# A change to a kernel

A Trainium2 kernel in raw Bass. Each change is traced through the code before it is run; then its result is given, and at the end why.

## The inputs

From the reference program:

~~~python
D_MODEL = 2048
BATCH = 1
SEQ = 512
DEPTH = 1
DEC_BATCH = 8
DEC_SEQ = 8
PAST_LEN = 4096
PAGE_SIZE = 128
N_META = 16
MIX_WIDTH = D_MODEL
GDN_HEAD_DIM = 128
GDN_HEADS = (MIX_WIDTH // 2) // GDN_HEAD_DIM
GDN_KEY_W = GDN_HEADS * GDN_HEAD_DIM
GDN_VAL_W = GDN_HEADS * GDN_HEAD_DIM
HG_HEAD_DIM = 128
HG_EXPAND = 128
HG_HEADS = (MIX_WIDTH - GDN_VAL_W) // HG_HEAD_DIM
HG_KEY_W = HG_HEADS * HG_EXPAND
HG_VAL_W = HG_HEADS * HG_HEAD_DIM
CONV_W = 4
CHUNK = 64
D_FF = 4 * D_MODEL
EPS = 1e-6
SPLIT_SIZES = (GDN_KEY_W, GDN_KEY_W, GDN_VAL_W, GDN_VAL_W, GDN_HEADS, GDN_HEADS,
               HG_KEY_W, HG_KEY_W, HG_VAL_W, HG_VAL_W)
N_IN = 2 * GDN_KEY_W + 2 * GDN_VAL_W + 2 * GDN_HEADS + 2 * HG_KEY_W + 2 * HG_VAL_W
kernel_name = "hymba_gdn_hgrn2_decoder_step"
_drawn_inputs = setup_inputs
def setup_inputs(seed: int = 0) -> dict:
    key = jax.random.key(seed)
    ks = jax.random.split(key, 20)
    f32 = jnp.float32
    nrm = lambda k, shape, s: jax.random.normal(k, shape, f32) * s
    dt = jnp.exp(jax.random.uniform(ks[9], (DEPTH, GDN_HEADS), f32)
                 * (math.log(0.1) - math.log(0.001)) + math.log(0.001))
    return {
        "x_prompt": nrm(ks[0], (BATCH, SEQ, D_MODEL), 1.0),
        "x_sample": nrm(ks[1], (DEC_BATCH, DEC_SEQ, D_MODEL), 1.0),
        "state_gdn_conv": nrm(ks[2], (DEPTH, DEC_BATCH, CONV_W - 1, 3 * GDN_KEY_W), 1.0),
        "state_gdn": nrm(ks[3], (DEPTH, DEC_BATCH, GDN_HEADS, GDN_HEAD_DIM, GDN_HEAD_DIM), 0.1),
        "state_hgrn": nrm(ks[4], (DEPTH, DEC_BATCH, HG_HEADS, HG_EXPAND, HG_HEAD_DIM), 0.5),
        "meta_tokens": nrm(ks[5], (N_META, D_MODEL), 1.0),
        "norm1_w": 1.0 + nrm(ks[6], (DEPTH, D_MODEL), 0.02),
        "w_in": nrm(ks[7], (DEPTH, D_MODEL, N_IN), D_MODEL ** -0.5),
        "conv_w": nrm(ks[8], (DEPTH, CONV_W, 3 * GDN_KEY_W), 0.5),
        "a_log": jnp.log(jax.random.uniform(ks[10], (DEPTH, GDN_HEADS), f32, 1.0, 16.0)),
        "dt_bias": dt + jnp.log(-jnp.expm1(-dt)),
        "gdn_norm_w": 1.0 + nrm(ks[11], (DEPTH, GDN_HEAD_DIM), 0.02),
        "hgrn_lb": nrm(ks[12], (DEPTH, HG_KEY_W), 0.1),
        "hgrn_norm_w": 1.0 + nrm(ks[13], (DEPTH, HG_HEAD_DIM), 0.02),
        "w_out": nrm(ks[14], (DEPTH, MIX_WIDTH, D_MODEL), MIX_WIDTH ** -0.5),
        "norm2_w": 1.0 + nrm(ks[15], (DEPTH, D_MODEL), 0.02),
        "w_up": nrm(ks[16], (DEPTH, D_MODEL, D_FF), D_MODEL ** -0.5),
        "w_down": nrm(ks[17], (DEPTH, D_FF, D_MODEL), D_FF ** -0.5),
        "final_norm_w": 1.0 + nrm(ks[18], (D_MODEL,), 0.02),
    }
def setup_inputs(seed=0):
    import zlib
    import numpy as np
    out = dict(_drawn_inputs(seed))
    spreads = {}
    factors = {'gdn_norm_w': 6.81, 'hgrn_norm_w': 6.804, 'norm2_w': 3.26, 'final_norm_w': 2.834}
    for name, (base, spread) in spreads.items():
        noise = np.random.default_rng([zlib.crc32(name.encode()), seed]).standard_normal(out[name].shape)
        drawn = base * np.exp(spread * noise) if base else spread * noise
        out[name] = __import__('jax').numpy.asarray(drawn.astype(out[name].dtype))
    for name, factor in factors.items():
        out[name] = (out[name] * factor).astype(out[name].dtype)
    return out
~~~

## The kernel

This version passes the check below. Parts that the changes do not touch are left out, as marked.

~~~python
from contextlib import ExitStack
import concourse.bass as bass
from concourse import mybir
F32 = mybir.dt.float32
F32R = mybir.dt.float32r
U8 = mybir.dt.uint8
ALU = mybir.AluOpType
ACT = mybir.ActivationFunctionType
AX = mybir.AxisListType
P = 128
D = 2048
KT = D // P
SB, ST = 8, 8
NS, NM, NP_ = SB * ST, 16, 512
T0 = NS + NM
N = T0 + NP_
HALF = N // 2
NW = 5
HEADS = 8
# ... lines 20 to 23 left out
TAPS = 4
PRE = TAPS - 1
USEQ = PRE + ST
UP0 = SB * USEQ
UW = UP0 + PRE + NM + NP_
CW = UW - PRE
UK = 8
# ... lines 31 to 33 left out
LEVELS = [1, 2, 4, 8, 16, 32, 64]
TN = N - NM
TH = TN // 2
KP = KT // 2
FORMS = 7
UP_PAIRS = DFF // P // 2
CHUNKS = UP_PAIRS // KP
PAIRS = UP_PAIRS + CHUNKS * KP
# ... lines 42 to 47 left out
MIX_GROUPS = [(0, 4), (4, 7), (8, 12), (12, 15)]
# ... lines 49 to 53 left out
EARLY = 8
# ... lines 55 to 84 left out
def w0(c):
# ... lines 86 to 92 stand in the diff
        eng.wait_ge(steps.sem, h * steps.n + i)
# ... lines 94 to 96 left out
        self.sem, self.names, self.n = sem, list(names), len(names)
        self.next = 0
        assert len(set(self.names)) == self.n
    def done(self, ins, name):
        assert self.names[self.next % self.n] == name, (self.names[self.next % self.n], name)
        self.next += 1
        ins.then_inc(self.sem, 1)
    def wait(self, eng, name, h):
        eng.wait_ge(self.sem, h * self.n + (self.names.index(name) + 1))
def spread(stages, first, last):
    n = len(stages)
# ... lines 108 to 116 stand in the diff
START_PE = ["conv_rows", "vec_rows"] + [f"turn{k}" for k in range(KT)] + ["rstd", "cols"]
# ... lines 118 to 139 stand in the diff
def hymba_kernel(nc, io):
    ctx = ExitStack()
    with ctx:
        def sb(name, shape, dt=F32, stack=ctx):
            return stack.enter_context(nc.sbuf_tensor(name, shape, dt))
        def sem(name):
# ... lines 146 to 151 stand in the diff
            y = sb("y", [P, NW, D], stack=s)
# ... lines 153 to 159 left out
        ident = sb("ident", [P, P])
        ones = sb("ones", [P, P])
# ... lines 162 to 178 left out
        with ExitStack() as s:
            tmp = sb("tmp", [P, 12200], stack=s)
# ... lines 181 to 188 stand in the diff
            b_rows = sb("b_rows", [16, N], stack=s)
            b_col = sb("b_col", [P, NW, 16], stack=s)
            e_col = sb("e_col", [P, NW, 16], stack=s)
            lb = sb("lb", [P, HEADS], stack=s)
# ... lines 193 to 206 stand in the diff
        def at(*shape):
# ... lines 208 to 216 left out
        qkv = at(3, N)
        rs = at(2, N)
        aT, qkd, xl, tm, tT = (at(NW, P) for _ in range(5))
        pc = at(NW, 64)
        vbt = at(4, P)
        kdt = at(NW, P)
        r0T, r, vn = at(P), at(P), at(P)
        sc = at(2, P)
        decay = tm
# ... lines 226 to 235 stand in the diff
        hvx = at(SB + 1, P)
        heb, hkd, h_arg, hkk, hqe = (at(N) for _ in range(5))
        hqq = at(HALF)
        hvt, hkdt, ha, hsc = (at(NW, P) for _ in range(4))
# ... lines 240 to 262 left out
                stage = sb("stage", [P, FORMS + 1, TH], stack=s2)
# ... lines 264 to 282 left out
        mx = ctx.enter_context(nc.psum_tensor("mx", [P, 4, 512], F32))
# ... lines 284 to 298 left out
            return first_sum if p == 0 and n < 3 else w_sum[:, 0 if n == 1 else 1]
# ... lines 300 to 305 stand in the diff
        s_unit = sem("unit_done")
# ... lines 307 to 312 left out
        s_hist = sem("history_loaded")
        s_hist_out = sem("history_stored")
# ... lines 315 to 357 left out
        gpe, gact, gdve, gpool = (Steps(sem("gdn_pe"), GDN_PE), Steps(sem("gdn_act"), GDN_ACT),
                                  Steps(sem("gdn_dve"), GDN_DVE), Steps(sem("gdn_pool"), GDN_POOL))
        hpe, hact, hdve = (Steps(sem("hg_pe"), HG_PE), Steps(sem("hg_act"), HG_ACT), Steps(sem("hg_dve"), HG_DVE))
# ... lines 361 to 364 left out
        cpe, cact, cdve = (Steps(sem("start_pe"), START_PE), Steps(sem("start_act"), START_ACT),
                           Steps(sem("start_dve"), START_DVE))
# ... lines 367 to 374 left out
        def _(sp):
# ... lines 376 to 505 left out
            for c in range(NW):
                rows = NS if c == 0 else P
# ... lines 508 to 514 left out
        def _(pool):
            step = [0]
            def built(ins):
                step[0] += 1
                ins.then_inc(s_mask, 1)
                pool.wait_ge(s_mask, step[0])
            def keep(ap, pattern, base, mult, op=ALU.is_ge, fill=0.0):
                built(pool.affine_select(out=ap, in_=ap, compare_op=op, fill=fill, base=base, pattern=pattern,
                                         channel_multiplier=mult))
            cw = io["conv_w"][0].rearrange("w (t p) -> (w t) p", p=P)
            pool.dma_start(conv_rows[:, :], cw).then_inc(s_small, 16)
            pool.dma_start(vec_rows[0:KT, :], io["norm1_w"][0].rearrange("(k p) -> k p", p=P)).then_inc(s_small, 16)
            pool.dma_start(vec_rows[KT:2 * KT, :], io["norm2_w"][0].rearrange("(k p) -> k p", p=P)).then_inc(s_small, 16)
            pool.dma_start(vec_rows[2 * KT:2 * KT + HEADS, :],
                           io["hgrn_lb"][0].rearrange("(k p) -> k p", p=P)).then_inc(s_small, 16)
            pool.dma_start(vec_rows[2 * KT + HEADS:2 * KT + HEADS + 1, :], io["gdn_norm_w"]).then_inc(s_small, 16)
            pool.dma_start(vec_rows[2 * KT + HEADS + 1:2 * KT + HEADS + 2, :], io["hgrn_norm_w"]).then_inc(s_small, 16)
            pool.dma_start(vec_rows[2 * KT + HEADS + 2:VEC_ROWS, :],
                           io["final_norm_w"].rearrange("(k p) -> k p", p=P)).then_inc(s_small, 16)
            built(pool.memset(ident[:, :], 0.0))
            keep(ident[:, :], [[-1, P]], 0, 1, ALU.not_equal, 1.0)
            built(pool.memset(ones[:, :], 1.0))
# ... lines 537 to 555 stand in the diff
            built(pool.memset(run[:, T0:N].rearrange("p (c t) -> p c t", c=4)[:, :, 0:1], 0.0))
# ... lines 557 to 569 left out
            for i, b in enumerate(LEVELS):
                right = masks[:, i, :].rearrange("p (n t b) -> p n t b", t=2, b=b)[:, :, 1, :]
# ... lines 572 to 593 left out
            def mixed(h, base):
                return (mix_dram[:, base + h, :] if isinstance(h, int)
# ... lines 596 to 602 stand in the diff
                else:
                    pool.wait_ge(s_spill[1], 32)
                settle(pool, pool_spare[:, 0:2], gset, "in", h)
                pool.dma_start(state[:, :, :], state_of("state_gdn", h)).then_inc(s_gst, 16)
# ... lines 607 to 610 left out
                pool.dma_start(hstate[:, :, :], state_of("state_hgrn", h)).then_inc(s_hst, 16)
# ... lines 612 to 619 stand in the diff
                        if not first:
                            gpe.wait(pool, "p64", h - 1)
# ... lines 622 to 628 left out
                pool.dma_start(state_of("gdn_sample", h), state[:, :, :]).then_inc(s_gst_out, 16)
# ... lines 630 to 637 left out
            def hg_side(h):
# ... lines 639 to 644 left out
                hdve.wait(pool, f"sc_{NW - 1}", h)
                settle(pool, pool_spare[:, 2:4], hset, "sc", h)
                pool.dma_start(state1_of("hgrn_prompt", h), hsc[:, NW - 1, :]).then_inc(s_hsc_out, 16)
                hdve.wait(pool, "y", h)
# ... lines 649 to 651 left out
                hdve.wait(pool, "sb", h)
                settle(pool, pool_spare[:, 2:4], hset, "sb", h)
# ... lines 654 to 659 stand in the diff
                gdn_in(h, False)
# ... lines 661 to 702 left out
        def win(ap, c, n=P):
            return ap[:, w0(c):w0(c) + n]
        def halves(ap):
            return ap[:, 0:N].rearrange("p (a n) -> p a n", a=2)
        def prompt(ap):
            return ap[:, T0:N].rearrange("p (c t) -> p c t", c=4)
        def level(ap, b):
            lo = 0 if b < 8 else NS if b == 8 else T0
            return ap[:, lo:N].rearrange("p (n t b) -> p n t b", t=2, b=b)
# ... lines 712 to 714 left out
        def ctok(c):
            return 0 if c == 0 else (T0 + P * (c - 1)) // 2
        def bank(i, a, n, rows=P):
            return mx[0:rows, i, a:a + n]
        def wins(i, n=NW, w=P):
            return mxf[:, 512 * i:512 * i + n * w].rearrange("p (c t) -> p c t", c=n)
        def sums(i):
            return mx[:, i:i + 2, 0:HALF]
        def pick(ap, h):
            return ap[:, h:h + 1] if isinstance(h, int) else ap[:, bass.ds(h, 1)]
        @block.tensor
        def _(pe):
# ... lines 727 to 786 left out
            def small_cols():
                cdve.wait(pe, "b", 0)
                cact.wait(pe, "e_exp", 0)
# ... lines 790 to 800 left out
# ... lines 801 to 812 stand in the diff
                    if not first:
                        hact.wait(pe, "oln", h - 1)
# ... lines 815 to 831 stand in the diff
                    gpe.done(ins, "scores")
# ... lines 833 to 835 left out
                elif stage == "turn_k":
# ... lines 837 to 846 stand in the diff
                    gpe.done(pe.transpose(bank(1, P, P), r0T, ident[:, :]), "turn_r0")
# ... lines 848 to 851 left out
                elif stage[0] == "p" and stage != "p64":
# ... lines 853 to 860 left out
                    for c in t_levels(b):
                        left = tm[:, c, :].rearrange("p (n t b) -> p n t b", t=2, b=b)[:, :, 0, :]
# ... lines 863 to 891 left out
                elif stage == "vn0":
                    W(gact, "t32")
                    W(gdve, "tt64")
# ... lines 895 to 905 stand in the diff
                    gpe.done(ins, "st0")
# ... lines 907 to 914 left out
                elif stage[:2] == "st":
                    c = int(stage[3:])
                    W(gact, f"vn_{c}")
# ... lines 918 to 923 stand in the diff
# ... lines 924 to 926 left out
            def hg(stage, h, next_first):
# ... lines 928 to 933 left out
                elif stage == "turn_v":
                    gact.wait(pe, "oln", h)
# ... lines 936 to 953 left out
# ... lines 954 to 963 stand in the diff
                    W(hact, "eb")
# ... lines 965 to 982 left out
            def conv_in(h, first):
# ... lines 984 to 992 stand in the diff
# ... lines 993 to 1020 left out
            def out_tile(q):
                m, vs = (q, [q]) if q < 2 * EARLY else (q - EARLY, [2 * (q - EARLY), 2 * (q - EARLY) + 1])
                k0 = UK if EARLY <= q < 2 * EARLY else 0
# ... lines 1024 to 1125 left out
        def _(act):
# ... lines 1127 to 1143 left out
            def dump(n):
                q, c = n // NW, n % NW
                rows = T0 if c == 0 else P
# ... lines 1147 to 1166 left out
            def small():
# ... lines 1168 to 1174 left out
                cdve.wait(act, "clamp", 0)
                cact.done(A(bag1, bag1, ACT.Ln, bias=1.0), "b_ln")
                cact.wait(act, "b_ln", 0)
# ... lines 1178 to 1180 left out
                cact.wait(act, "s_exp", 0)
# ... lines 1182 to 1184 left out
            def gdn(stage, h, first):
# ... lines 1186 to 1195 stand in the diff
                    done(A(gate, conv, ACT.Exp, scale=-1.0), "exp")
                    W(gdve, "clamp")
# ... lines 1198 to 1226 stand in the diff
                elif stage == "t1":
# ... lines 1228 to 1236 left out
                elif stage[0] == "t" and stage[1:].isdigit():
                    W(gpe, stage)
                    c0 = 0 if int(stage[1:]) <= 8 else 1
                    done(A(tT[:, c0:, :], wins(2, NW - c0), ACT.Copy), stage)
                elif stage == "vn0":
                    W(gpe, "vn0")
# ... lines 1243 to 1249 stand in the diff
                    done(A(vn, bank(1, P * (c - 1), P), ACT.Copy), stage)
                elif stage[:2] == "st":
                    c = int(stage[3:])
                    W(gpe, f"o_{c}")
# ... lines 1254 to 1268 stand in the diff
                done = hact.done
# ... lines 1270 to 1300 left out
                elif stage == "o":
                    W(hpe, "o0")
# ... lines 1303 to 1308 stand in the diff
                    W(hpe, "out")
# ... lines 1310 to 1312 left out
            def split_hi(n):
                k = K_ORDER[n]
                if k in (7, 15):
                    src = go if k == 7 else ho
                    (gdve if k == 7 else hdve).wait(act, "y", HEADS - 1)
                    A(h_hi[:, k, 0:NS], src[:, 0:NS], ACT.Copy)
                    A(h_hi[:, k, NS:TN], src[:, T0:N], ACT.Copy).then_inc(s_k_hi, 1)
                else:
                    g = [i for i, (k0, k1) in enumerate(MIX_GROUPS) if k0 <= k < k1][0]
                    act.wait_ge(s_mixin[g], 32)
                    A(h_hi[:, k, 0:TN], h_lo[:, k, 0:TN].bitcast(F32), ACT.Copy).then_inc(s_k_hi, 1)
            def head(h, first):
                for j in range(16):
                    hi_at(h, 16, 3 + j)
                    if j < 8:
                        for st, pos in HG_STAGES.items():
                            if pos // UK == j and not first:
# ... lines 1330 to 1335 stand in the diff
                                if st == "out" and h == HEADS - 1:
# ... lines 1337 to 1350 left out
            def square(m):
# ... lines 1352 to 1538 left out
        def _(dve):
            dve.memset(dve_spare[:, :], 0.0)
            TT, TS, STT = dve.tensor_tensor, dve.tensor_scalar, dve.scalar_tensor_tensor
# ... lines 1542 to 1613 left out
                cdve.done(dve.tensor_copy(e_col[:, :, :], bank(1, 0, 16 * NW).rearrange("p (c n) -> p c n", c=NW)), "cols")
# ... lines 1615 to 1625 left out
            def convolve(j, h):
                o = conv[:, j, :]
                for t in range(TAPS):
# ... lines 1629 to 1633 left out
                    if t == 0:
                        dve.wait_ge(s_evac, h * 8 + (2 + j))
                        gdve.wait(dve, "conv_in", h)
# ... lines 1637 to 1644 left out
            def gdn(stage, h, first):
                W = lambda steps, name: steps.wait(dve, name, h)
                done = gdve.done
# ... lines 1648 to 1655 stand in the diff
                    done(TS(gze, gze, BIG, None, ALU.min), "zclamp")
# ... lines 1657 to 1660 left out
                    done(TT(qkv[:, :, NS:N], conv[:, :, UP0:CW], gate[:, :, UP0:CW], ALU.mult), "qkv")
# ... lines 1662 to 1686 stand in the diff
                    done(TT(aT, wins(0), decay, ALU.mult), "at")
# ... lines 1688 to 1692 left out
                elif stage == "turn_k":
                    W(gpe, "turn_k")
                    e = e_col[:, :, h + HEADS:h + HEADS + 1] if isinstance(h, int) else e_col[:, :, bass.ds(h + HEADS, 1)]
# ... lines 1696 to 1702 stand in the diff
                    W(gpe, stage)
                    c0 = 0 if b <= 8 else 1
                    left = tm[:, c0:, :].rearrange("p c (n t b) -> p (c n) t b", t=2, b=b)[:, :, 0, :]
# ... lines 1706 to 1711 left out
                elif stage == "vn0":
                    W(gact, "vn0")
                    W(gpe, "scores")
# ... lines 1715 to 1723 stand in the diff
                    if not first:
                        dve.wait_ge(s_gsc_out, h * 16)
                    done(dve.tensor_copy(sc[:, 0, :], bank(2, 0, P)), "sc_0")
# ... lines 1727 to 1737 left out
                elif stage == "out":
# ... lines 1739 to 1742 left out
                    done(TT(go, go, gz[:, :], ALU.mult), "y")
# ... lines 1744 to 1753 stand in the diff
                o = level(h_arg, b)
                hact.wait(dve, f"e{b}", h)
# ... lines 1756 to 1762 stand in the diff
                b = LEVELS[i]
                W = lambda steps, name: steps.wait(dve, name, h)
# ... lines 1765 to 1770 stand in the diff
                    dve.copy_predicated(ha[NS:T0, 0, NS + 8:T0], pmask[NS:T0, i, m0:m0 + 8],
                                        mx[NS:T0, i % 2, m0:m0 + 8])
                right = ha[:, c0:, :].rearrange("p c (n t b) -> p (c n) t b", t=2, b=b)[:, :, 1, :]
# ... lines 1774 to 1776 left out
            def hg(stage, h, nxt):
# ... lines 1778 to 1814 left out
                    done(dve.tensor_copy(hkdt, wins(2)), "kdt")
# ... lines 1816 to 1818 left out
                    done(dve.tensor_copy(hsc[:, 0, :], bank(0, 0, P)), "sc_0")
# ... lines 1820 to 1847 left out
                elif stage == "out":
# ... lines 1849 to 1852 left out
# ... lines 1853 to 1871 stand in the diff
                h = h_hi[:, k, 0:TN].bitcast(F32)
                if k in (7, 15):
                    src = go if k == 7 else ho
                    TT(h_lo[:, k, 0:NS], src[:, 0:NS], h[:, 0:NS], ALU.subtract)
                    TT(h_lo[:, k, NS:TN], src[:, T0:N], h[:, NS:TN], ALU.subtract).then_inc(s_k_lo, 1)
                else:
                    TT(h_lo[:, k, 0:TN], h_lo[:, k, 0:TN].bitcast(F32), h, ALU.subtract).then_inc(s_k_lo, 1)
# ... lines 1879 to 2178 left out
    arrays, io = {}, {}
# ... lines 2180 to 2182 left out
        io[name] = nc.dram_tensor(f"in_{name}", a.shape, mybir.dt.from_np(a.dtype), kind="ExternalInput").ap()
    for name, shape in _OUTS:
        io[name] = nc.dram_tensor(f"out_{name}", shape, F32, kind="ExternalOutput").ap()
# ... lines 2186 to 2188 left out
~~~

## The check

Each version is built for the chip and then run in the instruction-level simulator with its race detector on. The run must end, and the outputs must be finite and agree with the reference within bounds. A version can fail by a data race, a semaphore race, a deadlock, NaN or inf, wrong values, a read of memory that it has not written, or a refusal by the build. The simulator fills memory that was never written with NaN and refuses most reads of bytes that still belong to an earlier tile.

## Change 1, to the kernel above

~~~diff
--- before.py
+++ after.py
@@ -86,7 +86,7 @@
     return 0 if c == 0 else T0 + P * (c - 1)
 def wn(c):
     return T0 if c == 0 else P
-MASK_STEPS = 5 + 1 + 2 + 2 + 4 + 5 + 4 + 1 + len(LEVELS) * (3 + NW) + NW
+MASK_STEPS = 5 + 2 + 4 + 5 + 4 + 1 + len(LEVELS) * (3 + NW) + NW
 def settle(eng, spare, steps, name, h):
     i = steps.names.index(name)
     if i or not isinstance(h, int) or h:
@@ -108,9 +108,10 @@
     return {s: first + (i * (last - first)) // max(n - 1, 1) for i, s in enumerate(stages)}
 INV = [b for b in LEVELS if b > 1]
 T_STEPS = [f"{s}{b}" for b in INV[:-1] for s in ("p", "tp", "t")]
-GDN_STAGES = {"gates": 0, "norms": 14, "rows": 15, "scores": 20, "turn_v": 21, "turn_k": 22, "ws0": 23, "turn_r0": 24,
+GDN_STAGES = {"gates": 0, "conv_out": 4, "norms": 14, "rows": 15, "scores": 18, "turn_v": 19, "turn_k": 20, "ws0": 21,
+              "turn_r0": 22,
               **spread(["t1"] + T_STEPS + ["p64", "tp64", "vn0", "st0"]
-                       + [f"{s}_{c}" for c in range(1, NW) for s in ("ws", "vn", "st")], 25, 57),
+                       + [f"{s}_{c}" for c in range(1, NW) for s in ("ws", "vn", "st")], 23, 57),
               "out": 61}
 HG_STAGES = {"gates": 0, "conv_in": 5, "gates_b": 8, "turn_v": 10, "turn_k": 18, "stw": 20, "diag": 22,
              **spread([f"l{b}" for b in LEVELS] + ["o", "out", "st0"], 24, 58)}
@@ -118,22 +119,22 @@
 START_ACT = ["ln", "exp", "a", "lb", "b_exp", "b_ln", "b_sig", "s_exp", "s_ln", "e_exp"]
 START_DVE = ["params", "ssq0"] + [f"x{k}" for k in range(KT)] + ["ssum", "diag", "rstd", "lb0", "lb1", "lb2", "lb3",
              "one_lb", "dt", "clamp", "abs", "soft", "g", "b", "e_arg", "cols"]
-GDN_PE = (["conv_in", "conv_out", "norms", "rows", "scores", "turn_v", "turn_k", "ws0", "turn_r0", "t1"] + T_STEPS
+GDN_PE = (["conv_in", "conv_out", "norms", "scores", "turn_v", "turn_k", "ws0", "turn_r0", "t1"] + T_STEPS
           + ["p64", "tp64", "vn0", "o0", "st0"] + [f"{s}_{c}" for c in range(1, NW) for s in ("ws", "vn", "st", "o")]
           + ["out"])
-GDN_ACT = (["conv_out", "exp", "ln", "sig", "zexp", "zln", "zsig", "square", "rln", "rexp", "brow", "eb", "decay",
-            "vt", "r0", "t1"] + [f"{s}{b}" for b in INV[:-1] for s in ("p", "t")] + ["p64", "vn0", "o0"]
+GDN_ACT = (["exp", "ln", "sig", "conv_out", "zexp", "zln", "zsig", "decay", "square", "eb", "rln", "rexp", "vt", "o0s",
+            "r0", "t1"] + [f"{s}{b}" for b in INV[:-1] for s in ("p", "t")] + ["p64", "vn0", "o0"]
            + [f"{s}_{c}" for c in range(1, NW) for s in ("vn", "o")] + ["osq", "oln", "oexp"])
-GDN_DVE = (["conv_in", "conv_0", "conv_1", "conv_2", "last", "sel", "clamp", "zclamp", "qkv", "zs", "qn", "kn", "kb",
-            "vb", "diff", "keb", "qe", "dm", "at", "qkd", "tt0", "tt1", "kd", "r0"] + [f"t{b}" for b in INV[:-1]]
-           + ["tt64", "vx", "sb_scale", "sb", "sc_0"] + [f"{s}_{c}" for c in range(1, NW) for s in ("r", "sc")]
+GDN_DVE = (["conv_in", "conv_0", "conv_1", "conv_2", "last", "diff", "clamp", "zclamp", "qkv", "zs", "dm", "vb", "kn",
+            "kb", "qn", "keb", "qe", "at", "qkd", "tt0", "tt1", "kd", "r0"] + [f"t{b}" for b in INV[:-1]]
+           + ["tt64", "vx", "sb_scale", "o0", "sb", "sc_0"] + [f"{s}_{c}" for c in range(1, NW) for s in ("r", "sc")]
            + ["y1", "y"])
 GDN_POOL = [f"x{b}" for b in INV]
 HG_PE = ["turn_v", "turn_k", "stw", "diag"] + [f"l{b}" for b in LEVELS] + ["o0", "o", "out", "st0"]
 HG_ACT = (["exp", "zexp", "ln", "lnlb", "sig", "zln", "zsig", "eb", "kdexp", "vt"] + [f"e{b}" for b in LEVELS]
           + ["o0", "o", "osq", "oln", "oexp"])
 LEVEL_DVE = [s for i, b in enumerate(LEVELS[1:]) for s in ([f"a{LEVELS[i]}", f"q{b}", f"kk{b}"] + ([f"arg{2 * b}"] if b < 64 else []))]
-HG_DVE = (["clamp", "zclamp", "g", "b", "k0", "k", "kdarg", "kd", "arg1", "vx", "kdt", "q1", "kk1", "arg2", "sc_0"]
+HG_DVE = (["clamp", "zclamp", "g", "b", "k0", "k", "kdarg", "kd", "arg1", "vx", "kdt", "q1", "arg2", "sc_0"]
           + [f"sc_{c}" for c in range(1, NW)] + ["diag", "qe", "zs"] + LEVEL_DVE + ["a64"]
           + ["y1", "y", "sb_scale", "sb"])
 HG_POOL = ["zero"]
@@ -146,6 +147,7 @@
             return ctx.enter_context(nc.semaphore(name))
         xT_dram = nc.dram_tensor("xT_scratch", [D, N], F32, kind="Internal").ap().rearrange("(k p) n -> p k n", p=P)
         mix_dram = nc.dram_tensor("mix_scratch", [D, N], F32, kind="Internal").ap().rearrange("(k p) n -> p k n", p=P)
+        rows_dram = nc.dram_tensor("rows_scratch", [2, HEADS, N], F32, kind="Internal").ap()
         u_dram = nc.dram_tensor("u_forms", [UP_PAIRS, FORMS + 1, P, TH], F32, kind="Internal").ap()
         x1_dram = nc.dram_tensor("x1_scratch", [KP, P, 4, TH], F32, kind="Internal").ap()
         with ExitStack() as s:
@@ -181,8 +183,8 @@
             u = sb("u", [P, 3, UW], stack=s)
             gz = sb("gz", [P, N], stack=s)
             hq, hf, hv, hz, ho = (sb(n, [P, N], stack=s) for n in ("hq", "hf", "hv", "hz", "ho"))
-            last = sb("last", [P, 3, (SB + 1) * PRE], stack=s)
-            hist_out = sb("hist_out", [(SB + 1) * PRE, 3, P], stack=s)
+            last = sb("last", [P, (SB + 1) * PRE, 3], stack=s)
+            hist_out = sb("hist_out", [3 * (SB + 1) * PRE, P], stack=s)
             state = sb("state", [P, SB, P], stack=s)
             hstate = sb("hstate", [P, SB, P], stack=s)
             beta_rows = sb("beta_rows", [16, N], stack=s)
@@ -193,14 +195,13 @@
             one_lb = sb("one_lb", [P, HEADS], stack=s)
             lb_tmp = sb("lb_tmp", [P, 2, HEADS], stack=s)
             conv_w = sb("conv_w_t", [P, TAPS, 3, HEADS], stack=s)
-            hist_in = sb("hist_in", [P, 3, P], stack=s)
+            hist_in = sb("hist_in", [3 * SB * PRE, P], stack=s)
             masks = sb("masks", [P, len(LEVELS), P], stack=s)
             pmask = sb("pmask", [P, len(LEVELS), NW * 64], U8, stack=s)
             imask = sb("imask", [P, NW, P], U8, stack=s)
             causal = sb("causal", [P, NW, P], stack=s)
             seq_rows = sb("seq_rows", [P, SB + 1], stack=s)
             run = sb("run", [P, N], stack=s)
-            one_hot = sb("one_hot", [16, 16], stack=s)
             dt_bias = sb("dt_bias_c", [16, 1], stack=s)
             a_exp = sb("a_exp", [16, 1], stack=s)
         top = [0]
@@ -226,10 +227,11 @@
         gze = xl.rearrange("p a b -> p (a b)")[:, 0:N]
         conv_f = conv.rearrange("p a b -> p (a b)")
         gate_f = gate.rearrange("p a b -> p (a b)")
-        b_row, eb, qe = (conv_f[:, i * N:i * N + N] for i in range(3))
+        eb, qe = (conv_f[:, i * N:i * N + N] for i in range(1, 3))
+        qe_keb = tmp[:, 2 * N:2 * N + 2 * 3 * CW].rearrange("p (a n) -> p a n", a=2)
         kb, vb, keb = (gate_f[:, i * N:i * N + N] for i in range(3))
         vx = gate_f[:, 0:(SB + 1) * P].rearrange("p (a b) -> p a b", a=SB + 1)
-        sel = [tT.rearrange("p a b -> p (a b)")[0:16, 0:N], kdt.rearrange("p a b -> p (a b)")[0:16, 0:N]]
+        beta_row, b_row = (t.rearrange("p a b -> p (a b)")[:, 0:N] for t in (kdt, tT))
         go = qkv[:, 0, :]
         top[0] = 3 * CW
         hl, hb, hk = (at(N) for _ in range(3))
@@ -300,6 +302,8 @@
         s_x = [sem(f"x_loaded{i}") for i in range(4)]
         s_small = sem("small_loaded")
         s_rates = sem("rates_loaded")
+        s_rows_out = sem("gate_rows_stored")
+        s_rows = sem("head_rows_loaded")
         s_w = [sem(f"weights_loaded{i}") for i in range(RAW)]
         s_hi = sem("weights_hi")
         s_lo = sem("weights_lo")
@@ -537,19 +541,16 @@
             built(pool.memset(eps[:, :], EPS))
             built(pool.memset(pool_spare[:, :], 0.0))
             assert step[0] == 5
-            hist = io["state_gdn_conv"][0].rearrange("b j n -> (b j) n").rearrange("r (t n) -> r t n", t=3)
-            hist_s = io["conv_sample"][0].rearrange("b j n -> (b j) n").rearrange("r (t n) -> r t n", t=3)
-            hist_p = io["conv_prompt"][0].rearrange("b j n -> (b j) n").rearrange("r (t n) -> r t n", t=3)
+            hist = io["state_gdn_conv"][0].rearrange("b j (t n) -> (b j t) n", t=3)
+            hist_s = io["conv_sample"][0].rearrange("b j (t n) -> (b j t) n", t=3)
+            hist_p = io["conv_prompt"][0].rearrange("b j (t n) -> (b j t) n", t=3)
             def cols(ap, h):
-                return ap[:, :, h * P:h * P + P] if isinstance(h, int) else ap[:, :, bass.ds(h * P, P)]
-            built(pool.memset(hist_in[:, :, :], 0.0))
-            pool.dma_start(hist_in[0:SB * PRE, :, :], cols(hist, 0)).then_inc(s_hist, 16)
+                return ap[:, h * P:h * P + P]
+            pool.dma_start(hist_in[:, :], cols(hist, 0)).then_inc(s_hist, 16)
             built(pool.memset(dt_bias[:, :], 0.0))
             built(pool.memset(a_exp[:, :], 0.0))
             pool.dma_start(dt_bias[HEADS:16, :], io["dt_bias"].rearrange("a n -> n a")).then_inc(s_rates, 16)
             pool.dma_start(a_exp[HEADS:16, :], io["a_log"].rearrange("a n -> n a")).then_inc(s_rates, 16)
-            built(pool.memset(one_hot[:, :], 0.0))
-            keep(one_hot[:, :], [[-1, 16]], 0, 1, ALU.not_equal, 1.0)
             built(pool.memset(run[:, :], 1.0))
             built(pool.memset(seq(run)[:, :, 0:1], 0.0))
             built(pool.memset(run[:, NS:NS + 1], 0.0))
@@ -596,7 +597,7 @@
                         else mix_dram[:, bass.ds(h + base, 1), :].rearrange("p k n -> p (k n)"))
             def hist_load(h):
                 gpe.wait(pool, "conv_in", h)
-                pool.dma_start(hist_in[0:SB * PRE, :, :], cols(hist, h + 1)).then_inc(s_hist, 16)
+                pool.dma_start(hist_in[:, :], cols(hist, h + 1)).then_inc(s_hist, 16)
             def gdn_in(h, first):
                 if not first:
                     pool.wait_ge(s_gst_out, h * 16)
@@ -612,8 +613,8 @@
             def gdn_side(h, first):
                 gact.wait(pool, "conv_out", h)
                 settle(pool, pool_spare[:, 0:2], gset, "hist_out", h)
-                pool.dma_start(cols(hist_s, h), hist_out[0:SB * PRE, :, :]).then_inc(s_hist_out, 16)
-                pool.dma_start(cols(hist_p, h), hist_out[SB * PRE:, :, :]).then_inc(s_hist_out, 16)
+                pool.dma_start(cols(hist_s, h), hist_out[0:3 * SB * PRE, :]).then_inc(s_hist_out, 16)
+                pool.dma_start(cols(hist_p, h), hist_out[3 * SB * PRE:, :]).then_inc(s_hist_out, 16)
                 gdve.wait(pool, "at", h)
                 for b in INV:
                     if b == 2:
@@ -654,6 +655,10 @@
                 pool.dma_start(state_of("hgrn_sample", h), hstate[:, :, :]).then_inc(s_hst_out, 16)
             gdn_in(0, True)
             hist_load(0)
+            cact.wait(pool, "b_sig", 0)
+            cdve.wait(pool, "b", 0)
+            pool.dma_start(rows_dram[0], beta_rows[0:HEADS, :]).then_inc(s_rows_out, 16)
+            pool.dma_start(rows_dram[1], b_rows[HEADS:16, :]).then_inc(s_rows_out, 16)
             gdn_side(0, True)
             for h in range(1, HEADS):
                 hg_in(h - 1)
@@ -801,12 +806,13 @@
             def gdn(stage, h, first):
                 W = lambda steps, name: steps.wait(pe, name, h)
                 if stage == "gates":
+                    pass
+                elif stage == "conv_out":
                     W(gdve, "last")
                     if not first:
                         hdve.wait(pe, "sb", h - 1)
-                    for j in range(3):
-                        ins = pe.transpose(bank(0, j * P, P, (SB + 1) * PRE), last[:, j, :], ident[:, :])
-                    gpe.done(ins, "conv_out")
+                    gpe.done(pe.transpose(bank(0, 0, P, 3 * (SB + 1) * PRE), last[:, :, :].rearrange("p q j -> p (q j)"),
+                                          ident[:, :]), "conv_out")
                 elif stage == "norms":
                     W(gact, "square")
                     W(gact, "conv_out")
@@ -815,17 +821,10 @@
                     token_sums(0, rs[:, 0, :])
                     gpe.done(token_sums(2, rs[:, 1, :]), "norms")
                 elif stage == "rows":
-                    W(gdve, "sel")
-                    W(gact, "rln")
-                    for i in range(2):
-                        for half in range(2):
-                            ins = mm(mx[:, 2 * i + half, 0:HALF], ones[0:16, :],
-                                     sel[i][:, half * HALF:half * HALF + HALF], start=True, stop=True)
-                    gpe.done(ins, "rows")
+                    pass
                 elif stage == "scores":
-                    W(gdve, "vb")
-                    W(gact, "brow")
-                    for i, right in ((0, kb), (2, qkv[:, 0, :])):
+                    for i, right, made in ((0, kb, "kb"), (2, qkv[:, 0, :], "qn")):
+                        W(gdve, made)
                         for c in range(NW):
                             ins = mm(mxf[:, 512 * i + c * P:512 * i + c * P + P], win(qkv[:, 1, :], c), win(right, c),
                                      start=True, stop=True)
@@ -837,10 +836,12 @@
                     W(gdve, "qkd")
                     gpe.done(turns(2, lambda c: win(qkv[:, 1, :], c), range(NW)), "turn_k")
                 elif stage == "ws0":
-                    W(gdve, "keb")
+                    W(gdve, "qe")
                     pe.wait_ge(s_gst, h * 16 + 16)
+                    both = bank(1, 0, 2 * NS).rearrange("p (a n) -> p a n", a=2)
                     for b in range(SB):
-                        ins = mm(bank(1, ST * b, ST), state[:, b, :], keb[:, ST * b:ST * b + ST], start=True, stop=True)
+                        ins = mm(both[:, :, ST * b:ST * b + ST], state[:, b, :], qe_keb[:, :, ST * b:ST * b + ST],
+                                 start=True, stop=True)
                     gpe.done(ins, "ws0")
                 elif stage == "turn_r0":
                     W(gdve, "r0")
@@ -895,11 +896,7 @@
                     gpe.done(mm(bank(1, 384, P), tT[:, 0, :], r, start=True, stop=True), "vn0")
                 elif stage == "st0":
                     W(gact, "vn0")
-                    for b in range(SB):
-                        mm(bank(3, ST * b, ST), state[:, b, :], qe[:, ST * b:ST * b + ST], start=b == 0,
-                           stop=False, skip_group_check=True)
-                    ins = mm(bank(3, 0, T0), vn, qkd[:, 0, 0:T0], start=False, stop=True, skip_group_check=True)
-                    gpe.done(ins, "o0")
+                    gpe.done(mm(bank(3, 0, T0), vn, qkd[:, 0, 0:T0], start=True, stop=True), "o0")
                     W(gdve, "vx")
                     for i, n_ in ((0, 4), (1, 4), (2, 1)):
                         ins = mm(bank(i, 0, n_ * P), kdt[:, 0, :], vx[:, 4 * i:4 * i + n_, :], start=True, stop=True)
@@ -918,6 +915,7 @@
                     gpe.done(mm(bank(2, P * (c - 1), P), kdt[:, c, :], vn, start=True, stop=True), stage)
                     if c == 1:
                         W(gact, "o0")
+                        W(gdve, "o0")
                     mm(bank(3, P * (c - 1), P), sc[:, (c - 1) % 2, :], win(qe, c), start=True, stop=False)
                     gpe.done(mm(bank(3, P * (c - 1), P), vn, qkd[:, c, :], start=False, stop=True), f"o_{c}")
                 else:
@@ -954,10 +952,12 @@
                 elif stage[0] == "l":
                     b = int(stage[1:])
                     i = LEVELS.index(b)
-                    W(hdve, f"kk{b}")
+                    W(hdve, f"kk{b}" if i else "q1")
                     W(hdve, "sc_4" if i < 2 else f"a{LEVELS[i - 2]}")
+                    n_ = 64 if b == 64 else P
                     for c in t_levels(b):
-                        ins = mm(bank(i % 2, 64 * c, 64), win(hkk, c), hqq[:, ctok(c):ctok(c) + 64], start=True, stop=True)
+                        left = win(hkk if i else hk, c, n_)
+                        ins = mm(bank(i % 2, 64 * c, 64, n_), left, hqq[:, ctok(c):ctok(c) + 64], start=True, stop=True)
                     hpe.done(ins, stage)
                 elif stage == "o":
                     W(hdve, "a64")
@@ -984,9 +984,8 @@
                 pe.wait_ge(s_hist, h * 16 + 16)
                 if not first:
                     gdve.wait(pe, "sc_4", h - 1)
-                for j in range(3):
-                    ins = pe.transpose(bank(2, P * j, P), hist_in[:, j, :], ident[:, :])
-                gpe.done(ins, "conv_in")
+                n_ = 3 * SB * PRE
+                gpe.done(pe.transpose(bank(2, 0, n_), hist_in[:, :], ident[0:n_, 0:n_]), "conv_in")
             def mixer_at(stages, run_stage, j):
                 def after(k):
                     for st, pos in stages.items():
@@ -1186,10 +1185,6 @@
                 W = lambda steps, name: steps.wait(act, name, h)
                 done = gact.done
                 if stage == "gates":
-                    W(gpe, "conv_out")
-                    if not first:
-                        act.wait_ge(s_hist_out, h * 32)
-                    done(A(hist_out[:, :, :], wins(0, 3)[0:(SB + 1) * PRE], ACT.Copy), "conv_out")
                     W(gdve, "conv_2")
                     if not first:
                         hdve.wait(act, "y", h - 1)
@@ -1198,29 +1193,33 @@
                     done(A(gate, gate, ACT.Ln, bias=1.0), "ln")
                     W(gact, "ln")
                     done(A(gate, gate, ACT.Exp, scale=-1.0), "sig")
+                    W(gpe, "conv_out")
+                    if not first:
+                        act.wait_ge(s_hist_out, h * 32)
+                    done(A(hist_out[:, :], bank(0, 0, P, 3 * (SB + 1) * PRE), ACT.Copy), "conv_out")
                     act.wait_ge(s_evac, h * 8 + 5)
                     done(A(gze, gz[:, :], ACT.Exp, scale=-1.0), "zexp")
                     W(gdve, "zclamp")
                     done(A(gze, gze, ACT.Ln, bias=1.0), "zln")
                     W(gact, "zln")
                     done(A(gze, gze, ACT.Exp, scale=-1.0), "zsig")
+                    W(gdve, "diff")
+                    done(A(decay, decay, ACT.Exp), "decay")
                     W(gdve, "qkv")
                     done(A(rs, qkv[:, 0:2, :], ACT.Square), "square")
+                    act.wait_ge(s_rows, h * 32 + 32)
+                    done(A(eb, b_row, ACT.Exp), "eb")
                 elif stage == "norms":
                     W(gpe, "norms")
                     done(A(rs.rearrange("p a (b n) -> p (a b) n", b=2), mx[:, :, 0:HALF], ACT.Ln, bias=eps[:, :]), "rln")
                     W(gact, "rln")
                     done(A(rs, rs, ACT.Exp, scale=-0.5), "rexp")
-                elif stage == "rows":
-                    W(gpe, "rows")
-                    done(A(halves(b_row), sums(2), ACT.Copy), "brow")
-                    W(gact, "brow")
-                    done(A(eb, b_row, ACT.Exp), "eb")
-                    W(gdve, "diff")
-                    done(A(decay, decay, ACT.Exp), "decay")
                 elif stage == "turn_v":
                     W(gpe, "turn_v")
                     done(A(vbt, wins(0, 4), ACT.Copy), "vt")
+                elif stage == "ws0":
+                    W(gpe, "ws0")
+                    done(A(go[:, 0:NS], bank(1, 0, NS), ACT.Copy), "o0s")
                 elif stage == "turn_r0":
                     W(gpe, "turn_r0")
                     done(A(r, bank(1, P, P), ACT.Copy), "r0")
@@ -1243,7 +1242,7 @@
                     done(A(vn, bank(1, 384, P), ACT.Copy), "vn0")
                 elif stage == "st0":
                     W(gpe, "o0")
-                    done(A(go[:, 0:T0], bank(3, 0, T0), ACT.Copy), "o0")
+                    done(A(go[:, NS:T0], bank(3, NS, NM), ACT.Copy), "o0")
                 elif stage[:2] == "vn":
                     c = int(stage[3:])
                     W(gpe, stage)
@@ -1254,15 +1253,19 @@
                     done(A(win(go, c), bank(3, P * (c - 1), P), ACT.Copy), f"o_{c}")
                     if c == NW - 1:
                         W(gact, f"o_{c}")
+                        W(gdve, "o0")
                         done(A(rs[:, 0, :], go, ACT.Square), "osq")
                 elif stage == "out":
                     W(gpe, "out")
                     done(A(halves(rs[:, 1, :]), sums(0), ACT.Ln, bias=eps[:, :], scale=1.0 / P), "oln")
                     W(gact, "oln")
                     done(A(rs[:, 1, :], rs[:, 1, :], ACT.Exp, scale=-0.5), "oexp")
+            def rows_load(h):
+                for i, row in enumerate((beta_row, b_row)):
+                    act.dma_start(row, rows_dram[i, h:h + 1, :].to_broadcast([P, N])).then_inc(s_rows, 16)
             def decays(b, h):
                 hdve.wait(act, f"arg{b}", h)
-                v = h_arg[:, (0 if b < 8 else NS if b == 8 else T0):N]
+                v = level(h_arg, b)[:, :, 1, :] if b == 1 else h_arg[:, (0 if b < 8 else NS if b == 8 else T0):N]
                 hact.done(A(v, v, ACT.Exp), f"e{b}")
             def hg(stage, h):
                 W = lambda steps, name: steps.wait(act, name, h)
@@ -1303,6 +1306,8 @@
                     done(A(ho[:, 0:T0], bank(2, 0, T0), ACT.Copy), "o0")
                     W(hpe, "o")
                     done(A(prompt(ho[:, :]), wins(3, 4), ACT.Copy), "o")
+                    if h < HEADS - 1:
+                        rows_load(h + 1)
                     W(hact, "o")
                     done(A(h_arg, ho[:, :], ACT.Square), "osq")
                 elif stage == "out":
@@ -1330,6 +1335,9 @@
                                 hg(st, h - 1)
                         if first and j == 1:
                             small()
+                        if first and j == 6:
+                            act.wait_ge(s_rows_out, 32)
+                            rows_load(0)
                     else:
                         for st, pos in GDN_STAGES.items():
                             if pos // UK == j - 8:
@@ -1648,8 +1656,11 @@
                 if stage == "gates":
                     if not first:
                         dve.wait_ge(s_hsc_out, h * 16)
-                    TS(sel[0], beta_rows[:, :], pick(one_hot, h), None, ALU.mult)
-                    done(TS(sel[1], b_rows[:, :], pick(one_hot, h + HEADS), None, ALU.mult), "sel")
+                    dve.wait_ge(s_rows, h * 32 + 32)
+                    for c in range(NW):
+                        ins = TS(decay[:, c, :], win(b_row, c), pick(b_col[:, c, :], h + HEADS), 0.0,
+                                 ALU.subtract, ALU.min)
+                    done(ins, "diff")
                     W(gact, "exp")
                     done(TS(gate, gate, BIG, None, ALU.min), "clamp")
                     W(gact, "zexp")
@@ -1662,25 +1673,21 @@
                     W(gact, "zsig")
                     done(TT(gz[:, :], gz[:, :], gze, ALU.mult), "zs")
                 elif stage == "norms":
+                    W(gact, "decay")
+                    done(TT(decay, decay, causal[:, :, :], ALU.mult), "dm")
+                    W(gdve, "qkv")
+                    done(TT(vb, qkv[:, 2, :], beta_row, ALU.mult), "vb")
                     W(gact, "rexp")
+                    done(TT(qkv[:, 1, :], qkv[:, 1, :], rs[:, 1, :], ALU.mult), "kn")
+                    W(gdve, "kn")
+                    done(TT(kb, qkv[:, 1, :], beta_row, ALU.mult), "kb")
                     done(STT(qkv[:, 0, :], qkv[:, 0, :], float(P) ** -0.5, rs[:, 0, :], ALU.mult, ALU.mult), "qn")
-                    done(TT(qkv[:, 1, :], qkv[:, 1, :], rs[:, 1, :], ALU.mult), "kn")
                 elif stage == "rows":
-                    W(gpe, "rows")
-                    W(gdve, "kn")
-                    done(TT(halves(kb), halves(qkv[:, 1, :]), sums(0), ALU.mult), "kb")
-                    done(TT(halves(vb), halves(qkv[:, 2, :]), sums(0), ALU.mult), "vb")
-                    W(gact, "brow")
-                    for c in range(NW):
-                        ins = TS(decay[:, c, :], win(b_row, c), pick(b_col[:, c, :], h + HEADS), 0.0,
-                                 ALU.subtract, ALU.min)
-                    done(ins, "diff")
                     W(gact, "eb")
                     W(gdve, "kb")
                     done(TT(keb, kb, eb, ALU.mult), "keb")
+                    W(gdve, "qn")
                     done(TT(qe, qkv[:, 0, :], eb, ALU.mult), "qe")
-                    W(gact, "decay")
-                    done(TT(decay, decay, causal[:, :, :], ALU.mult), "dm")
                 elif stage == "scores":
                     W(gpe, "scores")
                     W(gdve, "dm")
@@ -1696,7 +1703,7 @@
                     done(TT(kdt, wins(2), e.to_broadcast([P, NW, P]), ALU.mult), "kd")
                 elif stage == "ws0":
                     W(gpe, "ws0")
-                    TT(r0T[:, 0:NS], vb[:, 0:NS], bank(1, 0, NS), ALU.subtract)
+                    TT(r0T[:, 0:NS], vb[:, 0:NS], bank(1, NS, NS), ALU.subtract)
                     done(dve.tensor_copy(r0T[:, NS:P], vb[:, NS:P]), "r0")
                 elif stage[:2] == "tp" and stage != "tp64":
                     b = int(stage[2:])
@@ -1715,9 +1722,12 @@
                     done(TT(vx, vn.unsqueeze(1).to_broadcast([P, SB + 1, P]),
                             seq_rows[:, :].unsqueeze(2).to_broadcast([P, SB + 1, P]), ALU.mult), "vx")
                 elif stage == "st0":
-                    W(gpe, "o0")
+                    W(gpe, "ws0")
                     last_ = seq(eb)[:, :, ST - 1:ST].to_broadcast([P, SB, P])
                     done(TT(state[:, :, :], state[:, :, :], last_, ALU.mult), "sb_scale")
+                    W(gpe, "o0")
+                    W(gact, "o0s")
+                    done(TT(go[:, 0:NS], go[:, 0:NS], bank(3, 0, NS), ALU.add), "o0")
                     W(gpe, "st0")
                     W(gdve, "sb_scale")
                     done(TT(state[:, :, :], state[:, :, :], wins(0, SB), ALU.add), "sb")
@@ -1744,10 +1754,11 @@
             def level_arg(i, h):
                 b = LEVELS[i]
                 if i:
-                    hdve.wait(dve, f"kk{LEVELS[i - 1]}", h)
+                    hdve.wait(dve, "q1" if i == 1 else f"kk{LEVELS[i - 1]}", h)
                 v, o = level(hb, b), level(h_arg, b)
                 ref = v[:, :, 0, b - 1:b].to_broadcast([P, v.shape[1], b])
-                TT(o[:, :, 0, :], ref, v[:, :, 0, :], ALU.subtract)
+                if i:
+                    TT(o[:, :, 0, :], ref, v[:, :, 0, :], ALU.subtract)
                 hdve.done(TT(o[:, :, 1, :], v[:, :, 1, :], ref, ALU.subtract), f"arg{b}")
             def level_ops(i, h):
                 b = LEVELS[i]
@@ -1756,7 +1767,8 @@
                 if i:
                     hpe.wait(dve, f"l{LEVELS[i - 1]}", h)
                 hdve.done(TT(compact(hqq, b), level(hq, b)[:, :, 1, :], o[:, :, 1, :], ALU.mult), f"q{b}")
-                hdve.done(TT(level(hkk, b)[:, :, 0, :], level(hk, b)[:, :, 0, :], o[:, :, 0, :], ALU.mult), f"kk{b}")
+                if i:
+                    hdve.done(TT(level(hkk, b)[:, :, 0, :], level(hk, b)[:, :, 0, :], o[:, :, 0, :], ALU.mult), f"kk{b}")
                 if i + 1 < len(LEVELS):
                     level_arg(i + 1, h)
             def take_level(i, h):
@@ -1765,6 +1777,9 @@
                 W(hpe, f"l{b}")
                 W(hdve, f"a{LEVELS[i - 1]}" if i else "diag")
                 settle(dve, dve_spare, dset, f"l{b}", h)
+                if b == 64:
+                    hdve.done(dve.tensor_copy(ha[0:64, 1:, 64:P], wins(i % 2, NW, 64)[0:64, 1:, :]), "a64")
+                    return
                 c0 = 0 if b < 8 else 1
                 if b == 8:
                     m0 = NS // 2
@@ -1853,19 +1868,16 @@
                     done(TT(ho[:, :], ho[:, :], hz[:, :], ALU.mult), "y")
             def history(h):
                 gpe.wait(dve, "conv_in", h)
-                for j in range(3):
-                    ins = dve.tensor_copy(u[:, j, 0:UP0].rearrange("p (b t) -> p b t", b=SB)[:, :, 0:PRE],
-                                          bank(2, j * P, SB * PRE).rearrange("p (b t) -> p b t", b=SB))
-                gdve.done(ins, "conv_in")
+                gdve.done(dve.tensor_copy(u[:, :, 0:UP0].rearrange("p j (b t) -> p j b t", b=SB)[:, :, :, 0:PRE],
+                                          bank(2, 0, 3 * SB * PRE).rearrange("p (b q j) -> p j b q", b=SB, j=3)), "conv_in")
             def save_last(h):
                 dve.wait_ge(s_evac, h * 8 + 4)
                 if h == 0:
                     dve.wait_ge(s_spill[1], 32)
                 n_ = SB * PRE
-                for j in range(3):
-                    dve.tensor_copy(last[:, j, 0:n_].rearrange("p (b t) -> p b t", b=SB),
-                                    u[:, j, 0:UP0].rearrange("p (b t) -> p b t", b=SB)[:, :, ST:USEQ])
-                gdve.done(dve.tensor_copy(last[:, :, n_:n_ + PRE], u[:, :, UW - PRE:UW]), "last")
+                dve.tensor_copy(last[:, 0:n_, :].rearrange("p (b q) j -> p j b q", b=SB),
+                                u[:, :, 0:UP0].rearrange("p j (b t) -> p j b t", b=SB)[:, :, :, ST:USEQ])
+                gdve.done(dve.tensor_copy(last[:, n_:n_ + PRE, :].rearrange("p q j -> p j q"), u[:, :, UW - PRE:UW]), "last")
             def split_lo(n):
                 k = K_ORDER[n]
                 dve.wait_ge(s_k_hi, KT + n + 1)
~~~

### Trace

1. Hunks in order.
- `MASK_STEPS` loses 3. `GDN_STAGES` gains `conv_out` at 4 and moves `scores`..`turn_r0` to 18..22.
- The step lists are rewritten: `rows`, `brow`, `sel` and `kk1` go, ACT gains `o0s`, DVE gains `o0`.
- New `rows_dram` [2,8,592]. `last` becomes [128,27,3], `hist_out` [81,128], `hist_in` [72,128]; `one_hot` goes.
- New views: `qe_keb`, `beta_row` in `kdt`, `b_row` in `tT`. New semaphores: `s_rows_out`, `s_rows`.
- Pool: history DMAs reshaped; two row stores added.
- PE: one transpose each for `conv_in` and `conv_out`; `rows` is emptied; `scores` waits on `kb` and `qn`; `ws0` fills bank 1 columns 0..127; `o0` is one matmul; level 1 uses `hk`; level 64 uses 64 rows.
- ACT: `conv_out`, `decay` and `eb` move; `o0s` is added; `o0` is narrowed; `rows_load` is added.
- DVE: `diff`, `dm`, `vb` and `kb` move; `r0` reads `bank(1, NS, NS)`; the `o0` add and the `a64` copy are new; the history copies are merged.

2. Counts. One `hist_in` memset and two `one_hot` steps are removed, which matches the 3 taken from `MASK_STEPS`. ACT issues exp, ln, sig, conv_out, zexp, zln, zsig, decay, square, eb, rln, rexp, vt (19), o0s (21), r0 (22), as `GDN_ACT` lists. DVE issues diff, clamp, zclamp, qkv, zs, dm, vb, kn, kb, qn, keb, qe, and later sb_scale, o0, sb, sc_0, as `GDN_DVE` lists. The printed `done` calls agree with the lists.

3. History layout. Rows `(b j t)` number 8·3·3 = 72, each 1024 wide; head 7 takes columns 896..1023. The transpose gives [128,72] in bank 2, read back as `p (b q j)`, which is the same order. All 72 rows are loaded, so dropping the memset leaves no row unwritten. `last` flattened `(q j)` gives 81 rows: 0..71 sample, 72..80 prompt, matching `hist_s` and `hist_p`.

4. Can the `s_rows` waits be met by the wrong increments? Each load adds 32 and the waits are `h * 32 + 32`: 32 at head 0, 128 at head 3, 256 at head 7. The load for h+1 is issued in ACT's `hg` stage `o`. That is after ACT's own wait for h, and after `W(hpe, "o")`, which follows DVE work done after DVE's wait for h. Only one pair is ever in flight. `rows_load(0)` stands behind `act.wait_ge(s_rows_out, 32)`, and the stores stand behind `b_sig` and `b`.

5. Does the load overwrite live bytes? N = 592 and CW = 616. `conv`, `gate` and `at` are defined in lines left out; `top[0] = 3 * CW` is consistent with `conv` at 0 and `gate` at 1848. On that layout `tT` starts at 9216 and `kdt` at 10688.
- `b_row` (9216..9807) overlaps the tail of `hkdt` and `ha` (from 9312). The load follows `W(hpe, "o")`.
- `beta_row` lies above `hsc`, which ends at 10592.
- The GDN readers of `kdt` and `tT` precede PE `o_4`, which ACT has already awaited.
- What `tmp` holds at start-up, for `rows_load(0)`, is left out.

6. Moved GDN work.
- `eb` writes `conv_f[592:1184]` after `W(gdve, "qkv")`, the printed reader of `conv`.
- `vb` writes into `gate` after `W(gdve, "qkv")`.
- `decay` follows `diff`, and `dm` follows `decay`.
- Removing PE `rows` removes `W(gact, "rln")`. `scores` writes banks 0 and 1 after `kb`, which follows `W(gact, "rexp")`, so `rln` has finished with all four banks.
- Removing `W(gdve, "vb")` is harmless, since the count for `kb` includes `vb`.

7. `ws0` values. `qe_keb` starts at 1184 with step 3·616 = 1848, so a=0 is `qe` and a=1 is 3032 = `keb`; it ends at 4880, inside 12200. For b=0 the output is columns 0..7 and 64..71; for b=7 it is 56..63 and 120..127. Each `start=True` clears bits, not data, and nothing accumulates there. `o0s` takes the `qe` half and `r0` the `keb` half. `o0s` overwrites `qkv[:,0,0:64]` after `ws0`, which followed `scores` and `W(gdve, "qe")`. The values are right.

8. Who is on bank 1 after `ws0`?
- ACT: `W(gpe, "ws0")`, then `A(go[:, 0:NS], bank(1, 0, NS), ACT.Copy)`.
- DVE: `W(gpe, "ws0")`, then `TT(r0T[:, 0:NS], vb[:, 0:NS], bank(1, NS, NS), ALU.subtract)`.
- Both blocks are printed whole. Both are released by the same increment, cover all 128 partitions, and neither waits on the other.
- PE `turn_r0` has only `W(gdve, "r0")` before `pe.transpose(bank(1, P, P), r0T, ...)`. DVE first waits on `o0s` at `st0`, much later, so this write is unordered against ACT's read.

The Trainium skill, "PSUM — Partial Sum Buffer", states that two engines on one bank and quadrant at once collide, read against read and disjoint columns included. Before the change DVE alone read bank 1 here, and the PE write waited for it. The missing order is certain, from head 0 onward.

9. `st0`, bank 3. After `W(gpe, "o0")` ACT reads `bank(3, NS, NM)`, columns 64..79. DVE reads `bank(3, 0, NS)` after `W(gpe, "o0")` and `W(gact, "o0s")`, not ACT's `o0`. This is a second unordered pair on one bank, later in the head. The next writer is covered: c == 1 waits on both `o0` steps, and `osq` waits on DVE `o0`. `sb_scale` behind `ws0` is enough, because the `state` matmuls of `st0` are gone.

10. HGRN levels. At b=1 the left argument is ref − itself = 0, so the factor is 1 and `hk` equals the old `kk1`. `e1` reads only the right halves, which `arg1` writes. `arg2` waits on `q1`, the last reader of `h_arg`. At b=64, i=6 selects bank 0; rows 0..63 and columns 64c..64c+63 are copied to `ha[0:64, 1:, 64:P]` behind `W(hpe, "l64")`. Both shapes are [64,4,64]. `t_levels` is left out.

11. Deadlock? ACT blocks at j == 6 on the pool, which needs PE `conv_in`, `b_sig` (issued by `small()` at j == 1), `b` and `s_spill[1]`. ACT's wait on `conv_out` needs only `last` and `sb` of h−1 on PE, at position 4. No printed line closes a cycle; the spill lines are left out.

12. Weighing. Counts, layouts, values and the new semaphores close on printed lines. Two faults remain. The first met is bank 1 at head 0: ACT `o0s` against DVE `r0`, then against PE's `turn_r0` write. The shared read of bank 3 at `st0` comes after. The addresses are disjoint, so the failure depends on the conflict being judged by bank, which the check's race category includes. The forecast is a PSUM bank conflict at `ws0`/`turn_r0`.

Verdict before the run: it fails with a data race (chance of passing: 27 in 100).

### Result

The version failed with a data race.

~~~text
PsumBankConflict: PSUM bank conflict (core 0): Activation READ(mx) and the earlier DVE READ(mx) both use PSUM bank 5, partitions 0-31, and nothing orders them: the earlier instruction is DVE instruction #138 and engine Activation is only synchronized with DVE instructions through #134.
Prior Instruction I-28774 : DVE TensorTensor wait:S[gdn_pe]>=7 out=[dt.float32@tmp_set+11328:[[12200, 128], [1, 64]]] in=[dt.float32@tmp_set+2440:[[12200, 128], [1, 64]], dt.float32@mx_set+576:[[2048, 128], [1, 64]]] op=AluOpType.subtract 
Current Instruction I-24623 : ACT Activation wait:S[gdn_pe]>=7 out=[dt.float32@tmp_set+3696:[[12200, 128], [1, 64]]] in=[dt.float32@mx_set+512:[[2048, 128], [1, 64]], 0, 1, 0] func=ActivationFunctionType.Copy  update:S[gdn_act]++1
~~~

## Trying a fix

Step 8 found this: bank 5 is bank 1 of `mx`, DVE #138 is the `r0` subtract at offset 576, ACT at 512 is `o0s`; both carry only `gdn_pe` >= 7. DVE must wait for `o0s`. Step 9's bank 3 pair needs ACT's `o0` likewise.

~~~diff
--- before.py
+++ after.py
@@ -1704,4 +1704,5 @@
                 elif stage == "ws0":
                     W(gpe, "ws0")
+                    W(gact, "o0s")
                     TT(r0T[:, 0:NS], vb[:, 0:NS], bank(1, NS, NS), ALU.subtract)
                     done(dve.tensor_copy(r0T[:, NS:P], vb[:, NS:P]), "r0")
@@ -1727,5 +1728,5 @@
                     done(TT(state[:, :, :], state[:, :, :], last_, ALU.mult), "sb_scale")
                     W(gpe, "o0")
-                    W(gact, "o0s")
+                    W(gact, "o0")
                     done(TT(go[:, 0:NS], go[:, 0:NS], bank(3, 0, NS), ALU.add), "o0")
                     W(gpe, "st0")
~~~

The `r0` read now follows `o0s`, and PE's `turn_r0` write inherits that order through `r0`. The bank 3 add follows ACT's `o0`, whose count includes `o0s`. ACT reaches both steps without needing the DVE step that waits, so no cycle is added and no count changes. The remaining risk is a later fault in the HGRN levels or in the row load for the next head, where placement rests on left-out lines. Chance of passing: 80 in 100.

The patched version passed the check.

The run confirms that the two waits suffice in the simulator; the patched version was not run on a chip. The patch cures the fault: each wait orders two reads of one bank that nothing else ordered. ACT and DVE give up overlapping their reads at `ws0` and at `st0`; all that the change set out to do stays. The `st0` wait is not proven alone. No further pair shows in the printed lines.

## Why change 1 failed

The rule comes from the Trainium skill, "PSUM — Partial Sum Buffer": two engines may not use one bank and quadrant at once, even when both only read and their columns are disjoint. A shared wait on the PE step that produced the data leaves its two readers unordered.

Before the change DVE alone read bank 1 after `ws0`, and ACT alone read bank 3 after `o0`, so neither step had a second reader to order.

A chip would be harmed wherever two such reads overlap (not run): the page reports an error status and mostly wrong data for colliding readers.

The trace in hindsight. Step 8 decided the case, and step 9 named the second pair, which no run reported. One detail of step 8 is loose: `st0` has the first wait that names `o0s`, but DVE's printed `W(gact, "vn0")` comes earlier and its count already includes `o0s`. Both waits stand after the `r0` read and do not hold PE's `turn_r0` write, so the finding stands.

Step 5 rested on left-out definitions of `conv`, `gate` and `at`. The message confirms that layout at three places: `vb` at 2440, `go` at 3696, and `r0T` at 11328 = 10688 + 640. It also settles step 12's doubt, since conflicts are judged by bank.

Steps 5, 10 and 11 leaned on left-out lines (start-up contents of `tmp`, `t_levels`, the spills). The patched version keeps that code and passed, which clears it in the simulator only.

To carry over. When a change packs two matmul results into one PSUM bank, or adds an evacuation on a second engine, list every engine that touches that bank and quadrant after the producing step. A shared wait on the producer does not order two readers, and disjoint columns do not protect them.
